# A change to a kernel

A Trainium2 kernel in raw Bass. Each change is traced through the code before it is run; then its result is given, and at the end why.

## The inputs

From the reference program:

~~~python
D_MODEL = 1024
BATCH = 1
SEQ = 256
DEPTH = 1
CTX_LEN = 256
GRID_W = 64
MIX_W = D_MODEL
F_W = MIX_W // 2
F_GROUPS = 4
F_GROUP_W = F_W // F_GROUPS
DN_W = MIX_W - F_W
DN_HEADS = 4
DK = DN_W // DN_HEADS
DV = DN_W // DN_HEADS
QK_W = DN_HEADS * DK
V_W = DN_HEADS * DV
CONV_CH = 2 * QK_W + V_W
W_IN = F_W + CONV_CH + V_W + 4 * DN_HEADS
CONV_K = 3
CHUNK = 64
N_GROUPS = 4
EXPERTS_PER_GROUP = 8
N_EXPERTS = N_GROUPS * EXPERTS_PER_GROUP
TOP_K = 2
D_EXPERT = D_MODEL // 2
MOE_BLOCK = 128
EPS = 1e-6
DEPTH_2 = 2
N_MEM = 256
ROPE_THETA = 500000.0
Q_BLOCK = 128
MLA_HEADS = 8
MLA_NOPE = 64
MLA_ROPE = 32
MLA_V = 64
MLA_Q_LORA = 384
MLA_KV_LORA = 256
SGU_GROUPS = 4
SGU_GROUP_DIM = 64
SGU_WIDTH = SGU_GROUPS * SGU_GROUP_DIM
SGU_CHUNK = 128
DIFF_HEADS = 4
DIFF_QK_DIM = 32
DIFF_V_DIM = 2 * DIFF_QK_DIM
DIFF_ROT = (2 * DIFF_QK_DIM) // 4 // 2
MIX_WIDTH = MLA_HEADS * MLA_V + SGU_WIDTH + DIFF_HEADS * DIFF_V_DIM
P_CQ = MLA_Q_LORA
P_CKV = MLA_KV_LORA
P_KR = MLA_ROPE
def setup_inputs(seed=0):
    out = dict(first_inputs(seed))
    for name, value in second_inputs(seed + 1).items():
        if name != "x":
            out[name + "_2"] = value
    return out
def setup_inputs(seed=0):
    import zlib
    import numpy as np
    out = dict(_drawn_inputs(seed))
    spreads = {}
    factors = {'c_ctx': 3.241,
     'b_mod': 3.002,
     'norm1_g': 4.751,
     'onorm_g': 5.153,
     'norm2_g': 4.104,
     'b_group': 34.559,
     'b_router': 6.402,
     'mla_cq_g_2': 8.0,
     'mla_ckv_g_2': 4.325,
     'diff_lam_k1_2': 3.22,
     'diff_lam_k2_2': 3.563,
     'ffn_conv_b_2': 5.746,
     'sgu_norm_g_2': 3.955,
     'sgu_b_s_2': 4.087,
     'diff_sub_g_2': 3.681}
    for name, (base, spread) in spreads.items():
        noise = np.random.default_rng([zlib.crc32(name.encode()), seed]).standard_normal(out[name].shape)
        drawn = base * np.exp(spread * noise) if base else spread * noise
        out[name] = jnp.asarray(drawn.astype(out[name].dtype))
    for name, factor in factors.items():
        out[name] = (out[name] * factor).astype(out[name].dtype)
    return out
~~~

## The kernel

This version passes the check below. Parts that the changes do not touch are left out, as marked.

~~~python
from contextlib import ExitStack
import concourse.bass as bass
from concourse import mybir
F32 = mybir.dt.float32
I32 = mybir.dt.int32
ALU = mybir.AluOpType
ACT = mybir.ActivationFunctionType
AX = mybir.AxisListType
P = 128
D = 1024
T = 256
TT = T // P
KC = D // P
# ... lines 14 to 19 left out
SLOT = 2048
SLOTS = 12
# ... lines 22 to 27 left out
LAYERS = 2
SLOTN = 64
PAIRS = NEXP // 2
# ... lines 31 to 38 stand in the diff
S_EXP = 6
PAIRED = [k for k in range(2, 1 + 6 * LAYERS) if k % 2 == 0 or k < 6 * LAYERS - 2]
C_FIRST = 2 * P + 16 + N_FREQ
S_PRE = S_MOD_A + S_IN + S_MOD_B + S_OUT
BASE = 4
# ... lines 44 to 48 left out
    at, out = 0, {}
# ... lines 50 to 63 left out
def constants():
    import numpy as np
    c = np.zeros((P, N_CST), np.float32)
    def put(name, a):
        o, n = CST[name]
        c[:, o:o + n] = np.asarray(a, np.float64).reshape(P, n)
# ... lines 70 to 84 left out
    put("invf", np.tile(np.concatenate([f1, f2]), (P, 1)))
    put("first4", np.tile(np.arange(4, 0, -1), (P, 1)))
    put("first8", np.tile(np.arange(8, 0, -1), (P, 1)))
    put("iota", np.tile(np.arange(SLOTN), (P, 1)))
    return c, np.ascontiguousarray(dft, np.float32)
def trunk_kernel(nc, stream, par_d, row_d, cst_d, dft_d, xc_d, mem_d, pos_d, sguw_d, out_d):
    ctx = ExitStack()
    with ctx:
        def sb(name, shape, dt=F32):
            return ctx.enter_context(nc.sbuf_tensor(name, shape, dt))
        def sem(name):
            return ctx.enter_context(nc.semaphore(name))
        ring = sb("ring", [P, SLOTS, SLOT])
        cst = sb("cst", [P, N_CST])
        par = sb("par", [P, N_PAR])
        row = sb("row", [P, N_ROW])
        xT = sb("xT", [P, KC, T])
        small = sb("small", [P, 1600])
# ... lines 103 to 108 stand in the diff
            for d in dims:
                n *= d
            v = t[:, at:at + n]
            if len(dims) == 2:
                v = v.rearrange("p (a b) -> p a b", a=dims[0])
            elif len(dims) == 3:
                v = v.rearrange("p (a b c) -> p a b c", a=dims[0], b=dims[1])
            return v
# ... lines 117 to 135 left out
        def bank(b, *dims):
            n = 1
            for d in dims:
                n *= d
            k = -(-n // 512)
            v = ps[:, b:b + k, :].rearrange("p a b -> p (a b)")[:, 0:n]
            if len(dims) == 2:
                v = v.rearrange("p (a b) -> p a b", a=dims[0])
            elif len(dims) == 3:
                v = v.rearrange("p (a b c) -> p a b c", a=dims[0], b=dims[1])
            return v
# ... lines 147 to 166 left out
        cvec, rst = S(36), S(TT)
# ... lines 168 to 174 left out
        r1v = S(7, TT)
# ... lines 176 to 182 left out
        def A(at, *dims):
            return view(arena, at, *dims)
# ... lines 185 to 234 left out
        sq = A(2048, KC, T)
# ... lines 236 to 267 left out
        memn, km = [view(ring[:, (BASE + LATE + n) % SLOTS, :], 0, KC, T) for n in range(2)]
        vm = view(ring[:, (BASE + LATE + 2) % SLOTS, :], 0, TT, D)
# ... lines 270 to 288 stand in the diff
        proj_ps, proj_ev = sem("proj_ps"), sem("proj_ev")
        conv_ok, act_ok = sem("conv_ok"), sem("act_ok")
        l2_sq, l2_ps = sem("l2_sq"), sem("l2_ps")
        gate_v, gate_a, gate_ps = sem("gate_v"), sem("gate_a"), sem("gate_ps")
# ... lines 293 to 299 left out
        vt_ok, ks_ps, r_ok, t2_ps, v2_ok, vc_ok, st_ps, s_ok = [
            sem("ch_" + n) for n in ("vtok", "ks", "r", "t", "v2", "v", "st", "s")]
# ... lines 302 to 308 stand in the diff
        y_ps, ylow_ok, tr_ps, yhigh_ok = sem("y_ps"), sem("ylow_ok"), sem("tr_ps"), sem("yhigh_ok")
        hidT_ok, selT_ok = sem("hidT_ok"), sem("selT_ok")
        selw_ps = sem("selw_ps")
        rank_dn = sem("rank_dn")
        full2 = [sem(f"slot_full_late{i}") for i in range(LATE)]
        late_ps, late_ev, memN_ok = sem("late_ps"), sem("late_ev"), sem("memN_ok")
        shB_ok, sh_ps = [sem("shift_" + n) for n in ("in", "ps")]
        xq_ok, xs_ps, xr_ok, xc_ok, hc_ok = [sem("norm_" + n) for n in ("sq", "sum", "root", "x", "h")]
        y_sum, yg_ok = sem("proj_y"), sem("proj_yg")
        xp_ok = sem("norm_pairs")
        cq_ok, cs_ps, cv_ok, sm_ok = sem("cv_sq"), sem("cv_sum"), sem("cv_ok"), sem("small_root")
        free2 = sem("slots_free_late")
# ... lines 321 to 323 left out
        sc_ps, max_ok, exp_ok, p_ok, pt_ps, pt_ev, o2_ps, o2_ev = [
            sem("at_" + n) for n in ("sc", "max", "exp", "p", "pt", "ptev", "o", "oev")]
# ... lines 326 to 331 stand in the diff
            return 12 * l + (u if u < 4 else 4 + (u - 4) // 2 if u < 12 else u - 4)
        def blocks(v):
            v = v.rearrange("p (c h m) -> p h c m", c=KC, h=2)
            return v[:, 0, 0:4], v[:, 0, 4:8], v[:, 1, 0:4], v[:, 1, 4:8]
        def products(b):
            return bank(b, 8, P)
        hs2 = A(6656, 4, 4, P)
        wq = [A(10752, 4, 4, P), A(2048, 4, 4, P)]
        def sums_at(l, part, n):
            return W_SUMS * l + SUMS_AT[part] + n
        def joins_at(l, part, n):
            return W_JOINS * l + JOINS_AT[part] + n
        def y_at(l, part, n):
            return Y_SUMS * l + Y_AT[part] + n
        def win_slot(l):
            return out_slot(l, 0) - 9 - (KV_HEADS[l] + 4) // 2
        def out_slot(l, k):
            return up_slot(l, 0) - (14, 4)[k] - (2 if l + 1 < LAYERS else 0)
        def up_slot(l, i):
            n = KV_START // 2
            for k in range(l + 1):
# ... lines 353 to 359 stand in the diff
        def _(sp):
            sp.dma_start(par[:, 0:N_FIRST], par_d[:, 0:N_FIRST]).then_inc(ld_first, 16)
            sp.dma_start(cst[:, 0:C_FIRST], cst_d[:, 0:C_FIRST]).then_inc(ld_first, 16)
            for n in (0, 1, 2, 3, 4, S_MOD_A, 5, 6, 7):
                sp.dma_start(ring[:, n, :], stream[n]).then_inc(full[n], 16)
            sp.dma_start(cst[:, C_FIRST:], cst_d[:, C_FIRST:]).then_inc(ld_cst, 16)
            sp.dma_start(row[:, :], row_d).then_inc(ld_cst, 16)
            sp.dma_start(ring[:, S_MOD_A + 1, :], stream[S_MOD_A + 1]).then_inc(full[S_MOD_A + 1], 16)
            sp.dma_start(par[:, N_FIRST:], par_d[:, N_FIRST:]).then_inc(ld_par, 16)
            for n in range(S_MOD_A + 2, SLOTS):
                sp.dma_start(ring[:, n, :], stream[n]).then_inc(full[n], 16)
            for n in range(SLOTS, S_PRE):
                sp.wait_ge(free, pre_slot(n) + 1 if n < SLOTS + BASE else n - BASE + 1)
                sp.dma_start(ring[:, pre_slot(n), :], stream[n]).then_inc(full[pre_slot(n)], 16)
            def moe_slot(j):
                return ring[:, (BASE + j) % SLOTS, :]
            for j in range(SLOTS):
                if j < SLOTS - BASE:
                    sp.wait_ge(o_ps, 2)
                else:
                    sp.wait_ge(free, S_PRE - SLOTS + j + 1)
                sp.dma_start(moe_slot(j), stream[S_PRE + j]).then_inc(full[(BASE + j) % SLOTS], 16)
            with sp.Fori(1, PAIRS) as i:
                for j in range(SLOTS):
                    sp.wait_ge(free, i * SLOTS + (S_PRE + j + 1 - SLOTS))
                    sp.dma_start(moe_slot(j), stream[i * SLOTS + (S_PRE + j)]).then_inc(full[(BASE + j) % SLOTS], 16)
            sp.wait_ge(rounds_ok, 1)
            rounds = sp.value_load(rounds_i[0:1, 0:1], min_val=1, max_val=T // SLOTN)
            with sp.If(rounds > 1):
                with sp.Fori(1, rounds) as r:
                    with sp.Fori(0, PAIRS) as i:
                        for j in range(SLOTS):
                            sp.wait_ge(free, r * S_MOE + i * SLOTS + (S_PRE + j + 1 - SLOTS))
                            sp.dma_start(moe_slot(j), stream[i * SLOTS + (S_PRE + j)]).then_inc(full[(BASE + j) % SLOTS], 16)
# ... lines 394 to 396 left out
            for j in range(LATE):
                sp.wait_ge(free, rounds * S_MOE + (S_PRE + j + 1 - SLOTS))
                sp.dma_start(late_slot(j), stream[S_PRE + S_MOE + j]).then_inc(full2[j], 16)
            with sp.Fori(0, n2 // LATE - 1) as r:
                for j in range(LATE):
                    sp.wait_ge(free2, r * LATE + (j + 1))
                    sp.dma_start(late_slot(j), stream[r * LATE + (S_PRE + S_MOE + LATE + j)]).then_inc(full2[j], 16)
            for m in range(n2 // LATE * LATE, n2):
                sp.wait_ge(free2, m - LATE + 1)
                sp.dma_start(late_slot(m % LATE), stream[S_PRE + S_MOE + m]).then_inc(full2[m % LATE], 16)
# ... lines 407 to 419 left out
        def _(pool):
            nc.gpsimd.memset(arena[:, 6144:12960], 0.0).then_inc(zeroed, 1)
            def tt(out, a, b, op=ALU.mult):
                return nc.gpsimd.tensor_tensor(out, a, b, op)
            steps = [0]
            def link(ins):
                steps[0] += 1
                ins.then_inc(pl_step, 1)
                pool.wait_ge(pl_step, steps[0])
# ... lines 429 to 432 left out
            pool.wait_ge(free, SLOTS)
# ... lines 434 to 463 left out
            def pair_sums(k):
                for c in (2, 4):
                    pool.wait_ge(xq_ok, 8 * k + c + 2)
                    i = tt(sq[:, 0:2, :], sq[:, 0:2, :], sq[:, c:c + 2, :], ALU.add)
# ... lines 468 to 474 stand in the diff
                    mem_gain(memn, 1)
# ... lines 476 to 483 left out
            def link(ins):
                reached(mark(ins))
            return link, mark, reached
        def new_signal(eng):
            counts = {}
            def signal(ins, s, wait=True):
                counts[s.name] = counts.get(s.name, 0) + 1
                ins.then_inc(s, 1)
                if wait:
                    eng.wait_ge(s, counts[s.name])
                return counts[s.name]
            return signal
        @block.tensor
        def _(pe):
# ... lines 498 to 501 left out
            def mm(out, lhsT, rhs, start=True, stop=True, inc=None, tr=False, skip=False):
                if tr:
                    i = nc.tensor.transpose(out, lhsT, rhs)
                else:
                    i = nc.tensor.matmul(out, lhsT, rhs, start=start, stop=stop, skip_group_check=skip)
                if inc is not None:
                    i.then_inc(inc, 1)
                elif pend[0]:
                    i.then_inc(free2 if late[0] else free, pend[0])
                    pend[0] = 0
                return i
            def arrive():
                n = pos[0]
                pos[0] += 1
                if late[0]:
                    pe.wait_ge(full2[n % LATE], 16 * (n // LATE + 1))
                    return BASE + n % LATE
                pe.wait_ge(full[pre_slot(n)], 16 * pre_turn(n))
                return pre_slot(n)
            def release():
                pend[0] += 1
# ... lines 523 to 535 left out
            def job_b(s, src, t0, lo, n, tiles=1, kc=KC, width=None):
                b = job_bank()
                for t in range(tiles):
                    for c in range(kc):
                        last = c == kc - 1
# ... lines 541 to 956 left out
            def gather():
                for c in range(KC):
                    for t in range(TT):
                        mm(bank(0, KC, P)[:, c, :], h2tok[:, t, c * P:c * P + P],
                           sel[:, t].rearrange("p e n -> p (e n)"), t == 0, t == 1,
                           inc=g_ps if c % 4 == 3 and t else None)
# ... lines 963 to 969 left out
            with pe.Fori(0, rounds) as r:
                with pe.Fori(0, PAIRS // 2) as i:
                    for q in range(2):
# ... lines 973 to 977 left out
                        for j in range(4):
# ... lines 979 to 981 left out
                            for c in range(KC):
                                if j == 0 and c % 4 == 0:
                                    pe.wait_ge(hG_ok, at(2, 1 + c // 4))
                                for e in range(2):
                                    last = c == KC - 1
# ... lines 987 to 996 left out
                        for k in range(4):
                            mm(bank(0, 4, P)[:, k, :], hid[:, k * P:k * P + P], ident, tr=True,
                               inc=tr_ps if k == 3 else None)
                        pe.wait_ge(swt_ok, at(1, 1))
                        pe.wait_ge(hG_ok, at(2, 4))
                        for t in range(TT):
                            mm(bank(1, T)[:, t * P:t * P + P], selw[:, t].rearrange("p e n -> p (e n)"), ident, tr=True,
                               inc=selw_ps if t else None)
# ... lines 1005 to 1031 left out
            def late_a(s, half, mov, h_at=None, within=None):
                b = late_bank()
                for c in range(KC):
                    if within and c == 2:
                        within()
                    if h_at is not None:
                        pe.wait_ge(hc_ok, h_at + c + 1)
                    mm(bank(b, T), wA(s, c, half), mov[:, c, :], c == 0, c == KC - 1, late_ps if c == KC - 1 else None)
            def late_b(s, src, toks, lo, n, kc=KC, width=None, within=None):
                b = late_bank()
                for i, t in enumerate(toks):
                    for c in range(kc):
                        if within and c == 2:
                            within()
                        last = c == kc - 1
# ... lines 1047 to 1050 left out
            def mem_kv(l, n, src=memn, wait=None, within=None):
                for _ in range(n):
# ... lines 1053 to 1063 left out
                    if j % 2:
                        release()
            def sums(k):
                for c in (0, 1, 6, 7) if k in PAIRED else range(KC):
                    if k in PAIRED and c < 2:
                        pe.wait_ge(xp_ok, PAIRED.index(k) + 1)
# ... lines 1070 to 1076 stand in the diff
                        one, two = (mov, wt) if flip else (wt, mov)
                        mm(products(b)[:, r, :], one[:, c, :], two[:, c, :], c == 0, c == 3, inc if c == 3 else None)
                product(0, a11, src[:, 0:4, 0:P])
                product(1, a12, src[:, 4:8, 0:P])
                pe.wait_ge(wsum_ok, ready)
# ... lines 1082 to 1087 stand in the diff
                l, o = (k - 2) // 6, (k - 2) % 6 // 2
                assert pos[0] == out_slot(l, o)
                for n in range(4):
                    s = arrive()
                    if n in (1, 2):
                        seven((5, 2)[n - 1], s, src, hs, ws[n - 1], sums_at(l, ("mix", "mem")[o], n + 1), y_sum)
                        release()
# ... lines 1095 to 1118 left out
            for l in range(LAYERS):
# ... lines 1120 to 1154 left out
                def turn(k):
# ... lines 1156 to 1158 left out
                    if k < 2:
                        for c in range(2):
                            for t in range(TT):
                                mm(bank(b, 2, T)[:, c, t * P:t * P + P],
                                   dt_[:, t, k * 256 + c * P:k * 256 + c * P + P], ident, tr=True,
                                   inc=tq_ps if c and t else None)
                    else:
                        src = qt if k < 6 else kc
                        for hh in range(2):
                            hd = 2 * ((k - 2) % 4) + hh
                            for t in range(TT):
                                mm(bank(b, 2, T)[0:MLA_D, hh, t * P:t * P + P],
                                   src[:, t, hd * MLA_D:hd * MLA_D + MLA_D], ident, tr=True,
                                   inc=tq_ps if hh and t else None)
# ... lines 1173 to 1230 left out
                def turn_out(k):
                    pe.wait_ge(ot_ok, 2 * l + k + 1)
                    b = late_bank()
                    for c in range(2):
                        for t in range(TT):
                            mm(bank(b, 2, T)[:, c, t * P:t * P + P], (ob, ot)[k][:, t, c * P:c * P + P], ident, tr=True,
                               inc=late_ps if c and t else None)
                pe.wait_ge(ld_sgu, 16 * (l + 1))
                pe.wait_ge(ln_ok, 3 * l + 2)
                for t in range(TT):
                    for g in range(4):
                        mm(bank(2, TT * 4, 64)[:, 4 * t + g, :], sguw[:, g, :], zt[:, t, 256 + 64 * g:256 + 64 * g + 64],
                           inc=mix_ps if t and g == 3 else None)
# ... lines 1244 to 1305 left out
                for k in range(4):
# ... lines 1307 to 1311 left out
                    else:
                        if k:
                            pe.wait_ge(cb_ok, joins_at(l, "q", 2))
# ... lines 1315 to 1334 left out
                def up_first():
# ... lines 1336 to 1339 left out
                    for w in range(2):
                        s = arrive()
                        for half in range(2):
                            for c in range(KC):
                                last = c == KC - 1
                                if ahead and w + half == 0:
                                    pe.wait_ge(xq_ok, 8 * (n0 + 4) + c + 1)
                                elif half == 0 and w == int(ahead):
                                    pe.wait_ge(hc_ok, h0 + 16 + c + 1)
# ... lines 1349 to 1352 left out
                        release()
                def up(i):
                    assert pos[0] == up_slot(l, i)
                    for w in range(2):
                        s = arrive()
                        n = joins_at(l, "ffn", 2 * (i - 1) + w)
                        if i > 1:
# ... lines 1360 to 1383 stand in the diff
                    sums(n0 + 5)
        @block.scalar
        def _(act):
# ... lines 1387 to 1390 left out
            signal = new_signal(act)
# ... lines 1392 to 1400 left out
            def squares(dst, src, after=None):
# ... lines 1402 to 1404 left out
                A_(dst, src, ACT.Square).then_inc(sq_ok, 1)
            def evac_squares(y):
                norms[0] += 1
                for j in range(KC):
                    b = take()
                    i = A_(sq[:, j, :], bank(b, T), ACT.Square)
                    if j == KC - 1:
                        i.then_inc(sq_ok, 1)
# ... lines 1413 to 1415 left out
            def norm_root(dst=rs[:, 0:T]):
                act.wait_ge(ss_ps, norms[0])
# ... lines 1418 to 1422 left out
            A_(sqA[:, :, 0:T], ctxT, ACT.Square).then_inc(sq_ok, 1)
# ... lines 1424 to 1611 left out
            A_(memsq, memN, ACT.Square).then_inc(mem_sq, 1)
# ... lines 1613 to 1637 left out
            for i, t in enumerate((1, 0)):
                act.wait_ge(o_ps, i + 1)
                A_(sqo[:, t], bank(t, H1, P), ACT.Square).then_inc(o_sq, 1)
# ... lines 1641 to 1644 left out
            for c in range(KC):
                act.wait_ge(proj_ev, 22 + c)
# ... lines 1647 to 1659 stand in the diff
                with act.Fori(0, PAIRS // 2) as i:
                    for q in range(2):
# ... lines 1662 to 1682 left out
            def x_squares(x_at, g=None):
                for c in range(KC):
                    act.wait_ge(xc_ok, x_at + c + 1)
                    if g is not None:
                        nc.scalar.mul(xg[:, c, :], xT[:, c, :], g[:, c:c + 1])
                    A_(sq[:, c, :], xT[:, c, :], ACT.Square).then_inc(xq_ok, 1)
            def x_root(k):
                act.wait_ge(xs_ps, k + 1)
# ... lines 1691 to 1703 stand in the diff
                    i.then_inc(yg_ok, 1)
            def gap(k, x_at, l):
                x_root(k)
                if l < LAYERS:
                    evac_kv(l, KV_GAP[0] + 1)
                x_squares(x_at, PR(f"ffn_pre{l - 1}") if l == LAYERS else None)
                if l < LAYERS:
# ... lines 1711 to 1721 left out
            for l in range(LAYERS):
# ... lines 1723 to 1732 left out
                act.wait_ge(cb_ok, joins_at(l, "win", 1))
                A_(sq[:, 0:5, :], cv, ACT.Square).then_inc(cq_ok, 1)
# ... lines 1735 to 1845 left out
                for i in range(FFN_PAIRS):
                    f = FFN_PAIRS * l + i
                    q = i % 2
                    if i == 0:
# ... lines 1850 to 1855 stand in the diff
                            act.wait_ge(cb_ok, joins_at(l, "ffn", 2 * (i - 1) + k // 2 + 1))
                        a = A_(ca[:, q, k, :], cb[:, q, k, :] if i else bank(2 + k // 2, 2, T)[:, k % 2, :], ACT.Identity,
                               bias=PR(f"fbias{l}")[:, ch:ch + 1], scale=PR(f"fconv{l}", 3, 44)[:, 1, ch:ch + 1])
                    a.then_inc(tap_ok, 1)
                    act.wait_ge(conv2_ok, f + 1)
                    A_(ca[:, q, 0:2, :], ca[:, q, 0:2, :], ACT.Gelu_apprx_tanh).then_inc(gelu_ok, 1)
# ... lines 1862 to 1866 left out
            for n in range(2):
                act.wait_ge(xc_ok, 16 + 24 * LAYERS - 4 + 4 * n)
# ... lines 1869 to 1871 left out
        def _(dve):
            V = nc.vector
            link, mark, reached = new_step(dve, v_step)
            signal = new_signal(dve)
            MUL, ADD, SUB, MAX = ALU.mult, ALU.add, ALU.subtract, ALU.max
            def tt(out, a, b, op=MUL):
                return V.tensor_tensor(out, a, b, op)
# ... lines 1879 to 1902 left out
            for k in range(2):
                dve.wait_ge(sq_ok, k + 1)
# ... lines 1905 to 2123 left out
            for c in range(KC):
# ... lines 2125 to 2144 left out
                if c > 1:
                    dve.wait_ge(sq_ok, c + 2)
                    i = tt(sq[:, 0, :], sq[:, 0, :], sq[:, c - 1, :], ADD)
                    if c < KC - 1:
                        link(i)
                    else:
# ... lines 2151 to 2157 stand in the diff
                i = stt(logits[:, t, :], bank(7, 76)[:, 4 + 36 * t:40 + 36 * t], rst[:, t:t + 1], cvec)
            link(i)
# ... lines 2160 to 2171 left out
            first_max(r8b, m1, r8a, r8c, "first8", 8)
            link(stt(r8a, r8b, NEG, r8a))
            first_max(r8c, m2, r8a, r8c, "first8", 8)
            link(tt(r8a, r8b, r8c, ADD))
            for t in range(TT):
                i = tt(routed[:, t, :].rearrange("p (g e) -> p g e", g=4), over(r4b[:, t, :], [P, 4, 8], 2),
# ... lines 2178 to 2184 stand in the diff
            def pair(v, at):
                return v[:, :, at].unsqueeze(3).to_broadcast([P, TT, 2, SLOTN])
# ... lines 2187 to 2194 left out
            signal(V.tensor_copy(rounds_i[:, :], rounds_f[:, 0:1]), rounds_ok)
            def shifted(p, k):
                tt(hG[:, p, 4 * k:4 * k + 4, :], bank(k, 4, P),
                   over(mods[:, 3 * KC + 4 * k:3 * KC + 4 * k + 4, 0], [P, 4, P], 2), ADD).then_inc(hG_ok, 1)
# ... lines 2199 to 2205 stand in the diff
            link(V.reciprocal(w1, w1))
            link(tt(w2, w1, dd))
# ... lines 2208 to 2245 left out
            def scaled(dst, k, g, done):
                x_rstd(k)
                for c in range(KC):
                    stt(dst[:, c, :], xT[:, c, :], g[:, c:c + 1], rs[:, 0:T], MUL, MUL).then_inc(done, 1)
            def add_scaled(y, k, m):
                x_rstd(k)
                dve.wait_ge(yg_ok, 4 * m + 4)
# ... lines 2253 to 2263 left out
            for l in range(LAYERS):
# ... lines 2265 to 2267 left out
                def token_sums(v, to=hs):
                    b11, b21, b12, b22 = v[:, 0:4, 0:P], v[:, 4:8, 0:P], v[:, 0:4, P:T], v[:, 4:8, P:T]
# ... lines 2270 to 2273 left out
                def weight_sums(n, to):
                    dve.wait_ge(full2[n % LATE], 16 * (n // LATE + 1))
                    a11, a12, a21, a22 = blocks(ring[:, (BASE + n % LATE) % SLOTS, :])
                    link(tt(to[:, 0], a21, a22, ADD))
                    tt(to[:, 2], a11, a21, SUB)
                    link(tt(to[:, 1], to[:, 0], a11, SUB))
                    tt(to[:, 3], a12, to[:, 1], SUB).then_inc(wsum_ok, 1)
                def halves(v):
                    return v.rearrange("p (a t) -> p a t", a=2)
                def join(b, low, high, w):
                    m = products(b)
                    two = [P, 2, P]
                    u = halves(ub[:, w])
                    link(V.tensor_copy(first_p[:, w], m[:, 0, :]))
                    link(tt(low, over(first_p[:, w], two), m[:, 1:3, :], ADD))
                    link(tt(u, over(low[:, 1], two), m[:, 5:7, :], ADD))
                    tt(low[:, 1], u[:, 0], m[:, 3, :], ADD)
                    tt(high, over(u[:, 1], two), m[:, 4:6, :], ADD).then_inc(cb_ok, 1)
# ... lines 2292 to 2314 left out
                def rotate(x1, x2, c, s, o1, o2, t, put=None):
# ... lines 2316 to 2319 left out
                    put = put or (lambda v: v)
# ... lines 2321 to 2417 left out
                def out_sums(v, o):
# ... lines 2419 to 2422 left out
                    for n in range(2):
                        dve.wait_ge(y_sum, y_at(l, ("mix", "mem")[o], n + 2))
# ... lines 2425 to 2430 left out
                dve.wait_ge(hc_ok, 24 * l + 16)
# ... lines 2432 to 2434 left out
                for u in range(12, 16):
                    if u < 14:
                        dve.wait_ge(y_sum, y_at(l, "q", u - 11))
# ... lines 2438 to 2444 left out
                if l + 1 == LAYERS:
                    dve.wait_ge(up_ps, (UP_SUMS + 1) * l + 1)
                    tt(bank(2, 2, T), bank(2, 2, T), over(rs[:, 0:T], [P, 2, T])).then_inc(hc_ok, 1)
                fw = PR(f"fconv{l}", 3, 44)
                def side_taps(i):
                    q = i % 2
                    dve.wait_ge(tap_ok, FFN_PAIRS * l + i + 1)
                    for side in range(2):
                        for k in range(4):
                            ch = 2 * i + k % 2 + 22 * (k // 2)
                            src = cb[:, q, k, :] if i else bank(2 + k // 2, 2, T)[:, k % 2, :]
                            dst = ca[:, q, k, 1:T] if side == 0 else ca[:, q, k, 0:T - 1]
                            src = src[:, 0:T - 1] if side == 0 else src[:, 1:T]
                            ins = stt(dst, src, fw[:, 2 * side, ch:ch + 1], dst)
# ... lines 2459 to 2483 stand in the diff
def tiles(w, n):
    k, m = w.shape
    return w.reshape(k // 128, 128, m // n, n).transpose(2, 1, 0, 3).reshape(m // n, 128, -1)
def kernel(**inputs):
    import numpy as np
    import concourse.bacc as bacc
# ... lines 2490 to 2492 left out
    at = [0]
    def put(t):
        stream[at[0]:at[0] + t.shape[0], :, :t.shape[2]] = t
        at[0] += t.shape[0]
# ... lines 2497 to 2506 left out
        put(np.stack([tiles(w, 512) for w in a["w_down"][0, pair]], 1).reshape(4, P, SLOT))
    put(tiles(a["mem_w_kv_2"][0], 256)[:KV_START // 2])
    for l in range(LAYERS):
# ... lines 2510 to 2513 left out
        win, kv = tiles(wp, 256), tiles(a["mem_w_kv_2"][l], 256)
# ... lines 2515 to 2519 left out
        put(kv[6:])
        put(tiles(a["mem_w_q_2"][l], 256))
        put(tiles(a["mem_w_o_2"][l], 256))
        if l + 1 < LAYERS:
            ahead = tiles(a["mem_w_kv_2"][l + 1], 256)
            put(ahead[:2])
        up, down = tiles(a["ffn_w_up_2"][l], 256), a["ffn_w_down_2"][l]
# ... lines 2527 to 2535 stand in the diff
    par = np.zeros((P, N_PAR), np.float32)
# ... lines 2537 to 2570 left out
    arrays = {
        "stream": stream, "par": par, "row": row, "cst": cst, "dft": dft,
        "xc": np.stack([chan(a["ctx"][0]), chan(a["x"][0])]),
        "mem": chan(a["mem_2"][0]),
# ... lines 2575 to 2581 stand in the diff
        args.append(nc.dram_tensor(k, v.shape, mybir.dt.from_np(v.dtype), kind="ExternalInput").ap())
    out = nc.dram_tensor("out_y", (P, KC, T), F32, kind="ExternalOutput").ap()
# ... lines 2584 to 2587 left out
~~~

## The check

Each version is built for the chip and then run in the instruction-level simulator with its race detector on. The run must end, and the outputs must be finite and agree with the reference within bounds. A version can fail by a data race, a semaphore race, a deadlock, NaN or inf, wrong values, a read of memory that it has not written, or a refusal by the build. The simulator fills memory that was never written with NaN and refuses most reads of bytes that still belong to an earlier tile.

## Change 1, to the kernel above

~~~diff
--- before.py
+++ after.py
@@ -31,8 +31,8 @@
 FFN_PAIRS = DFF // 256
 LATE = 9
 UP_SUMS = 2 * (FFN_PAIRS - 1)
-W_SUMS, SUMS_AT = UP_SUMS + 15, {"win": 0, "mix": 5, "q": 8, "mem": 11, "ffn": 14}
-W_JOINS, JOINS_AT = UP_SUMS + 10, {"win": 0, "mix": 4, "q": 6, "mem": 8, "ffn": 10}
+W_SUMS, SUMS_AT = UP_SUMS + 15 + FFN_PAIRS, {"win": 0, "mix": 5, "q": 8, "mem": 11, "ffn": 14}
+W_JOINS, JOINS_AT = UP_SUMS + 14, {"win": 0, "mix": 4, "q": 6, "mem": 8, "ffn": 10, "down": 10 + UP_SUMS}
 Y_SUMS, Y_AT = 18, {"win": 0, "mix": 4, "q": 8, "mem": 10, "ffn": 14}
 KV_START, KV_HEADS, KV_GAP = 4, (8, 4), (1, 2, 1)
 S_MOD_A, S_MOD_B, S_IN, S_OUT = 8, 16, 10, 4
@@ -103,6 +103,7 @@
         ipos = sb("ipos", [P, TT], I32)
         rounds_i = sb("rounds_i", [P, 1], I32)
         arena = sb("arena", [P, 21504])
+        extra = sb("extra", [P, 4096])
         ps = ctx.enter_context(nc.psum_tensor("ps", [P, 8, 512], F32))
         def view(t, at, *dims):
             n = 1
@@ -270,19 +271,24 @@
         qm = A(12800, KC, T)
         cat2, yb2 = A(8704, KC, T), A(6656, KC, T)
         ca = A(8704, 2, 4, T)
-        fT = A(10752, 2, 2, T)
+        f_all = [A(6656 + 512 * i, 2, T) for i in range(4)] + [A(10752 + 512 * i, 2, T) for i in range(2)] \
+            + [view(extra, 512 * i, 2, T) for i in range(5)]
+        f_sums = [view(extra, 2560 + 512 * i, 4, P) for i in range(3)]
         xg = A(8704, KC, T)
         warm = S(1)
         hs = A(11776, 4, 4, P)
         ws = [A(13824 + 2048 * w, 4, 4, P) for w in range(2)]
         cb = A(17920, 2, 4, T)
         ub, first_p = A(19968, 2, T), A(20480, 2, P)
+        wf = [ws[1], A(2048, 4, 4, P), ws[0]]
+        ffn_out = A(17920, KC, T)
+        down_order = (2, 3, 0, 1)
         ld_first, ld_par, ld_cst, ld_x, ld_mem, ld_dft, ld_sgu, out_done = [
             sem(n) for n in ("ld_first", "ld_par", "ld_cst", "ld_x", "ld_mem", "ld_dft", "ld_sgu", "out_done")]
         full = [sem(f"slot_full{i}") for i in range(SLOTS)]
         free = sem("slots_free")
         v_step, a_step, zeroed = sem("v_step"), sem("a_step"), sem("zeroed")
-        sq_ok, ss_ps, x_ok = sem("sq_ok"), sem("ss_ps"), sem("x_ok")
+        sq_ok, ss_ps = sem("sq_ok"), sem("ss_ps")
         root_ok = sem("root_ok")
         first_v, first_a, mod_ps, mods_ok = sem("first_v"), sem("first_a"), sem("mod_ps"), sem("mods_ok")
         modrow_ok, modt_ps = sem("modrow_ok"), sem("modt_ps")
@@ -302,7 +308,6 @@
         aq_ok, qe_ok = sem("q_aq"), sem("q_e")
         o_ps, o_sq, osum_ok, o_ok = [
             sem("o_" + n) for n in ("ps", "sq", "sum", "ok")]
-        rt_v, rt_a = sem("rt_v"), sem("rt_a")
         gu_ps, sg_ok, hid_ok, moe_ps = sem("gu_ps"), sem("sg_ok"), sem("hid_ok"), sem("moe_ps")
         tok_ps, rank_ps, zeros_ok, rounds_ok = sem("tok_ps"), sem("rank_ps"), sem("zeros_ok"), sem("rounds_ok")
         sel_ok, swt_ok, g_ps, hG_ok = sem("sel_ok"), sem("swt_ok"), sem("g_ps"), sem("hG_ok")
@@ -326,6 +331,7 @@
         ln_ok, mix_ps, ob_ok = sem("ln_ok"), sem("mix_ps"), sem("ob_ok")
         ot_ok = sem("ot_ok")
         memn_ok = sem("memn_ok")
+        dn_ps, third_ok = sem("ffn_down"), sem("ffn_third")
         up_ps, tap_ok, conv2_ok, gelu_ok, f_ok, wsum_ok, cb_ok = [
             sem("ffn_" + n) for n in ("up", "tap", "conv", "gelu", "f", "sums", "joined")]
         def outs_at(l, u):
@@ -353,7 +359,21 @@
                 n += 23 + (KV_HEADS[k] + 4) // 2 + (2 if k + 1 < LAYERS else 0)
                 if k < l:
                     n += 3 * FFN_PAIRS + 2
-            return n + (3 * i - 1 if i else 0)
+            return n + 2 * i
+        def ffn_slot(l, n):
+            return up_slot(l, 1) + n
+        def down_blocks(v):
+            v = v.rearrange("p (k h q m) -> p h k q m", k=2, h=2, q=4)
+            return v[:, 0, 0], v[:, 0, 1], v[:, 1, 0], v[:, 1, 1]
+        def ffn_blocks(l, n):
+            slot = ring[:, (BASE + ffn_slot(l, n) % LATE) % SLOTS, :]
+            return (blocks if n < UP_SUMS else down_blocks)(slot)
+        def up_done(l, n):
+            return (UP_SUMS + 1) * l + n + 2 + l // (LAYERS - 1)
+        def down_done(l, i):
+            return (FFN_PAIRS - 2) * l + i + 1
+        def third_at(l, n):
+            return (UP_SUMS + FFN_PAIRS) * l + n + 1
         turn_bank = (1, 3, 4, 1)
         block = ctx.enter_context(nc.Block())
         @block.sync
@@ -468,7 +488,33 @@
                     if c == 2:
                         link(i)
                 i.then_inc(xp_ok, 1)
+            def ffn(l):
+                def third(n):
+                    j = ffn_slot(l, n)
+                    pool.wait_ge(full2[j % LATE], 16 * (j // LATE + 1))
+                    if n == 0:
+                        pool.wait_ge(hc_ok, 24 * l + 24)
+                    elif 3 <= n < UP_SUMS + 3:
+                        pool.wait_ge(up_ps, up_done(l, n - 3))
+                    elif n >= UP_SUMS + 3:
+                        pool.wait_ge(dn_ps, down_done(l, n - UP_SUMS - 3))
+                    a11, a12, a21, a22 = ffn_blocks(l, n)
+                    tt(wf[n % 3][:, 2], a11, a21, ALU.subtract).then_inc(third_ok, 1)
+                for n in range(3):
+                    third(n)
+                for i in range(FFN_PAIRS):
+                    if i:
+                        third(2 * i + 1)
+                        third(2 * i + 2)
+                    f = FFN_PAIRS * l + i
+                    pool.wait_ge(gelu_ok, f + 1)
+                    pool.wait_ge(conv2_ok, f + 1)
+                    tt(f_all[i], ca[:, i % 2, 0:2, :], ca[:, i % 2, 2:4, :]).then_inc(f_ok, 1)
+                for n in range(UP_SUMS + 3, UP_SUMS + FFN_PAIRS):
+                    third(n)
             for k in PAIRED:
+                if k % 6 == 0:
+                    ffn(k // 6 - 1)
                 pair_sums(k)
                 if k == 3:
                     pool.wait_ge(late_ps, LATE_JOBS["kv_end0"])
@@ -1070,7 +1116,7 @@
                     else:
                         pe.wait_ge(xq_ok, 8 * k + c + 1)
                     mm(bank(3, T), ones, sq[:, c, :], c == 0, c == KC - 1, xs_ps if c == KC - 1 else None)
-            def seven(b, s, src, hsum, wsum, ready, done, flip=False):
+            def seven(b, s, src, hsum, wsum, ready, done, flip=False, third=None):
                 a11, a12, a21, a22 = blocks(ring[:, s % SLOTS, :])
                 def product(r, wt, mov, inc=None):
                     for c in range(4):
@@ -1082,6 +1128,8 @@
                 product(4, a22, hsum[:, 3])
                 product(5, wsum[:, 0], hsum[:, 0])
                 product(2, wsum[:, 1], hsum[:, 1])
+                if third is not None:
+                    pe.wait_ge(third_ok, third)
                 product(6, wsum[:, 2], hsum[:, 2])
                 product(3, wsum[:, 3], src[:, 4:8, P:T], done)
             def out_proj(k, src, chunk_ready):
@@ -1360,24 +1408,44 @@
                             pe.wait_ge(cb_ok, n - 1)
                         elif w:
                             pe.wait_ge(conv2_ok, FFN_PAIRS * l + 1)
-                        seven(2 * w, s, h, hs, ws[w], sums_at(l, "ffn", 2 * (i - 1) + w + 2), up_ps)
+                        at = 2 * (i - 1) + w
+                        seven(2 * w, s, h, hs, wf[at % 3], sums_at(l, "ffn", at + 2), up_ps, third=third_at(l, at))
                         release()
-                def down(i):
-                    f = FFN_PAIRS * l + i
-                    s = arrive()
-                    pe.wait_ge(f_ok, f + 1)
-                    for o in range(KC):
-                        for k in range(2):
-                            mm(bank(4 + o // 2, 2, T)[:, o % 2, :],
-                               ring[:, s % SLOTS, k * 1024 + o * P:k * 1024 + o * P + P], fT[:, i % 2, k, :],
-                               i == 0 and k == 0 and o % 2 == 0, False, skip=True,
-                               inc=y_sum if i == FFN_PAIRS - 1 and k and o % 2 else None)
-                    release()
+                def down(steps):
+                    slots = [arrive() for _ in steps]
+                    for i, s in zip(steps, slots):
+                        assert BASE + (ffn_slot(l, UP_SUMS + i)) % LATE == s
+                    tail = len(steps) > 1
+                    def product(i, s, r, p):
+                        at = UP_SUMS + i
+                        a11, a12, a21, a22 = down_blocks(ring[:, s % SLOTS, :])
+                        f, fs, w = f_all[i], f_sums[i % 3], wf[at % 3]
+                        wt, mov = {0: (a11, f[:, 0, 0:P]), 1: (a12, f[:, 1, 0:P]), 2: (w[:, 1], fs[:, 1]),
+                                   3: (w[:, 3], f[:, 1, P:T]), 4: (a22, fs[:, 3]), 5: (w[:, 0], fs[:, 0]),
+                                   6: (w[:, 2], fs[:, 2])}[r]
+                        last = r == 3 and (tail or p == down_order[3])
+                        mm(products(2 * p)[:, r, :], wt[:, p, :], mov, i == 0 and r in (0, 4), False, skip=True,
+                           inc=None if not last else dn_ps if not tail else y_sum if i == steps[-1] else None)
+                    def sums_ready(i):
+                        pe.wait_ge(wsum_ok, sums_at(l, "ffn", UP_SUMS + i + 2))
+                        pe.wait_ge(third_ok, third_at(l, UP_SUMS + i))
+                    for i in steps:
+                        pe.wait_ge(f_ok, FFN_PAIRS * l + i + 1)
+                        sums_ready(i)
+                    for p in down_order:
+                        if steps[0] == 0 and p < 2:
+                            pe.wait_ge(cb_ok, joins_at(l, "ffn", UP_SUMS - 1 + p))
+                        for i, s in zip(steps, slots):
+                            for r in (0, 1, 4, 5, 2, 6, 3):
+                                product(i, s, r, p)
+                    for _ in steps:
+                        release()
                 up_first()
-                for i in range(FFN_PAIRS):
-                    if i + 1 < FFN_PAIRS:
-                        up(i + 1)
-                    down(i)
+                for i in range(1, FFN_PAIRS):
+                    up(i)
+                for i in range(FFN_PAIRS - 2):
+                    down([i])
+                down([FFN_PAIRS - 2, FFN_PAIRS - 1])
                 if l + 1 < LAYERS:
                     gap(n0 + 5, l + 1)
                 else:
@@ -1647,13 +1715,13 @@
                 A_(sq[:, c, :], xT[:, c, :], ACT.Square).then_inc(sq_ok, 1)
             act.wait_ge(ss_ps, 2)
             root(rst, bank(7, TT), D).then_inc(root_ok, 1)
-            act.wait_ge(x_ok, 1)
+            act.wait_ge(gate_v, 4)
             for t in range(TT):
                 act.wait_ge(tok_ps, t + 1)
                 A_(h2tok[:, t, :], bank(3 + 2 * t, D), ACT.Copy, scale=rst[:, t:t + 1]).then_inc(norm_ok, 1)
-            act.wait_ge(rt_v, 1)
+            act.wait_ge(gate_v, 5)
             A_(r4a, r4a, ACT.Exp)
-            A_(r1v[:, 2], r1v[:, 2], ACT.Exp).then_inc(rt_a, 1)
+            A_(r1v[:, 2], r1v[:, 2], ACT.Exp).then_inc(gate_a, 1)
             act.wait_ge(rounds_ok, 1)
             rounds = act.value_load(rounds_i[0:1, 0:1], min_val=1, max_val=T // SLOTN)
             with act.Fori(0, rounds) as r:
@@ -1691,13 +1759,22 @@
                 root(rs[:, 0:T], bank(3, T), D).then_inc(xr_ok, 1)
             def y_squares(m, y, g):
                 A_(warm, C("ones")[:, 0:1], ACT.Sqrt)
+                if m % 3 == 2:
+                    for k, p in enumerate(down_order):
+                        act.wait_ge(cb_ok, joins_at(m // 3, "down", k + 1))
+                        A_(sq[:, 2 * k:2 * k + 2, :], ffn_out.rearrange("p (h q) t -> p q h t", h=2)[:, p], ACT.Square)\
+                            .then_inc(xq_ok, 2)
+                        for c in (p, p + 4):
+                            i = nc.scalar.mul(y[:, c, :], ffn_out[:, c, :], g[:, c:c + 1])
+                        i.then_inc(yg_ok, 1)
+                    return
                 for n in range(4):
-                    joined = n in (1, 2) and m % 3 < 2
+                    joined = n in (1, 2)
                     out = cb[:, 0, 2 * n - 2:2 * n, :] if joined else bank(4 + n, 2, T)
                     if joined:
                         act.wait_ge(cb_ok, joins_at(m // 3, ("mix", "mem")[m % 3], n))
                     else:
-                        act.wait_ge(y_sum, y_at(m // 3, ("mix", "mem", "ffn")[m % 3], n + 1))
+                        act.wait_ge(y_sum, y_at(m // 3, ("mix", "mem")[m % 3], n + 1))
                     A_(sq[:, 2 * n:2 * n + 2, :], out, ACT.Square).then_inc(xq_ok, 2)
                     for c in (2 * n, 2 * n + 1):
                         i = nc.scalar.mul(y[:, c, :], out[:, c % 2, :], g[:, c:c + 1])
@@ -1850,6 +1927,8 @@
                         act.wait_ge(up_ps, (UP_SUMS + 1) * l + 1 + l // (LAYERS - 1))
                         if l + 1 == LAYERS:
                             act.wait_ge(hc_ok, 24 * LAYERS + 1)
+                    elif i > 1:
+                        act.wait_ge(f_ok, f - 1)
                     for k in range(4):
                         ch = 2 * i + k % 2 + 22 * (k // 2)
                         if i and k % 2 == 0:
@@ -2151,7 +2230,7 @@
                         i.then_inc(ha_ok, 1)
             dve.wait_ge(root_ok, roots[0] + 1)
             roots[0] += 1
-            signal(V.reciprocal(rst, rst), x_ok)
+            signal(V.reciprocal(rst, rst), gate_v)
             m, den, m1, m2, w1, w2, dd = r1v[:, 0], r1v[:, 1], r1v[:, 3], r1v[:, 4], r1v[:, 5], r1v[:, 6], r1v[:, 2]
             lg, le = logits[:, :, 0:4], logits[:, :, 4:36]
             for t in range(TT):
@@ -2178,7 +2257,7 @@
                        over(r8a[:, t, :], [P, 4, 8]))
             signal(i, zeros_ok)
             link(tt(r4a, lg, col(m, 4), SUB))
-            signal(tt(dd, m2, m1, SUB), rt_v)
+            signal(tt(dd, m2, m1, SUB), gate_v)
             dve.wait_ge(rank_ps, 1)
             link(tt(rank, bank(2, 96)[:, 0:64].rearrange("p (t e) -> p t e", t=TT), routed))
             link(ts(rank, rank, -1.0, ADD))
@@ -2199,7 +2278,7 @@
             for k in range(2):
                 dve.wait_ge(g_ps, 1 + k)
                 shifted(0, k)
-            dve.wait_ge(rt_a, 1)
+            dve.wait_ge(gate_a, 4)
             link(V.tensor_reduce(den, r4a, axis=AX.X, op=ADD))
             link(ts(w1, dd, 1.0, ADD))
             link(tt(w1, w1, den))
@@ -2459,25 +2538,41 @@
                         if side == 0:
                             link(ins)
                     signal(ins, conv2_ok, False)
+                def slot_sums(n):
+                    j = ffn_slot(l, n)
+                    if n >= UP_SUMS + 3:
+                        dve.wait_ge(dn_ps, down_done(l, n - UP_SUMS - 3))
+                    if n >= UP_SUMS:
+                        i = n - UP_SUMS
+                        dve.wait_ge(f_ok, FFN_PAIRS * l + i + 1)
+                        v, to = f_all[i], f_sums[i % 3]
+                        b11, b21, b12, b22 = v[:, 0, 0:P], v[:, 1, 0:P], v[:, 0, P:T], v[:, 1, P:T]
+                        link(tt(to[:, 0], b12, b11, SUB))
+                        tt(to[:, 2], b22, b12, SUB)
+                        link(tt(to[:, 1], b22, to[:, 0], SUB))
+                        tt(to[:, 3], b21, to[:, 1], SUB)
+                    dve.wait_ge(full2[j % LATE], 16 * (j // LATE + 1))
+                    a11, a12, a21, a22 = ffn_blocks(l, n)
+                    to = wf[n % 3]
+                    link(tt(to[:, 0], a21, a22, ADD))
+                    link(tt(to[:, 1], to[:, 0], a11, SUB))
+                    tt(to[:, 3], a12, to[:, 1], SUB).then_inc(wsum_ok, 1)
                 dve.wait_ge(hc_ok, 24 * l + 24)
                 token_sums(h)
-                for w in range(2):
-                    weight_sums(up_slot(l, 1) + w, ws[w])
+                for n in range(3):
+                    slot_sums(n)
                 for i in range(FFN_PAIRS):
-                    f = FFN_PAIRS * l + i
-                    more = 0 < i < FFN_PAIRS - 1
                     if i:
                         for w in range(2):
-                            dve.wait_ge(up_ps, (UP_SUMS + 1) * l + 2 * i + w + l // (LAYERS - 1))
+                            dve.wait_ge(up_ps, up_done(l, 2 * (i - 1) + w))
                             join(2 * w, halves(cb[:, i % 2, 2 * w, :]), halves(cb[:, i % 2, 2 * w + 1, :]), w)
-                    if more:
-                        weight_sums(up_slot(l, i + 1), ws[0])
+                            slot_sums(2 * i + 1 + w)
                     side_taps(i)
-                    if more:
-                        weight_sums(up_slot(l, i + 1) + 1, ws[1])
-                    dve.wait_ge(gelu_ok, f + 1)
-                    dve.wait_ge(conv2_ok, f + 1)
-                    tt(fT[:, i % 2], ca[:, i % 2, 0:2, :], ca[:, i % 2, 2:4, :]).then_inc(f_ok, 1)
+                for n in range(UP_SUMS + 3, UP_SUMS + FFN_PAIRS):
+                    slot_sums(n)
+                for k, p in enumerate(down_order):
+                    dve.wait_ge(y_sum, y_at(l, "ffn", k + 1))
+                    join(2 * p, halves(ffn_out[:, p, :]), halves(ffn_out[:, p + 4, :]), k % 2)
                 add_scaled(yb, n0 + 5, 3 * l + 2)
 def rows_of(v, k):
     return v.reshape(-1, k, 128).transpose(2, 0, 1).reshape(128, -1)
@@ -2527,9 +2622,7 @@
         down = down.reshape(FFN_PAIRS, 2, P, D).transpose(0, 2, 1, 3).reshape(FFN_PAIRS, P, 2 * D)
         for i in range(FFN_PAIRS):
             put(np.stack([up[i], up[FFN_PAIRS + i]]))
-            if i:
-                put(down[i - 1:i])
-        put(down[FFN_PAIRS - 1:])
+        put(down)
         if l + 1 < LAYERS:
             put(ahead[2:4])
     assert at[0] == S_ALL
@@ -2575,7 +2668,7 @@
         "pos": a["positions_2"].reshape(TT, P).T,
         "sguw": a["sgu_w_s_2"].transpose(0, 3, 1, 2),
     }
-    nc = bacc.Bacc("TRN2", target_bir_lowering=False, num_devices=1)
+    nc = bacc.Bacc("TRN2", target_bir_lowering=False, num_devices=1, dynamic_dma_scratch_size=1024)
     args = []
     arrays = {"in_" + k: np.ascontiguousarray(v) for k, v in arrays.items()}
     for k, v in arrays.items():
~~~

### Trace

1. Hunks in order.
- Constants: `W_SUMS` +11 per layer, `W_JOINS` +4, new key "down".
- Buffers: `extra` [P,4096] (16 KiB), `f_all`, `f_sums`, `wf`, `ffn_out` (A(17920), the bytes of `cb`), `down_order = (2, 3, 0, 1)`.
- Semaphores: `x_ok`, `rt_v`, `rt_a` go, `gate_v`/`gate_a` stand in; `dn_ps`, `third_ok` are new.
- Helpers: `up_slot` becomes n+2i; `ffn_slot`, `down_blocks`, `up_done`, `down_done`, `third_at`.
- Pool: `ffn(l)` makes `wf[..][:, 2]` and the gated product.
- PE: `seven` waits for `third`; `down` becomes seven products over banks 0-7.
- ACT: gate counts, `y_squares` for m%3==2, a wait on `f_ok`.
- DVE: `slot_sums`, four final joins.
- Host: `put(down)` after all ups; `dynamic_dma_scratch_size=1024`.

2. Counts. The `22 * (k // 2)` in the taps and `f_all` of 4+2+5 give FFN_PAIRS=11, so UP_SUMS=20. Sums: token sums are number 15, slot n is `sums_at(..., n + 2)`=16+n, and n=0..30 ends at 46 = 20+15+11. Joins: 10+20+4=34. `third_ok`: 3 + 20 (n=3..22) + 8 (n=23..30) = 31 per layer, matching `third_at`. `dn_ps`: i=0..8, nine, matching `(FFN_PAIRS - 2) * l`. `y_sum`: four from the tail step i=10. All agree.

3. Stream. Up pair 0 takes 2 slots, pairs 1..10 take 20, down takes 11: 33 as before. `ffn_slot(l, 20+i)` = up_slot(l,0)+22+i, which is `pos` when `down` arrives there. The asserts hold.

4. Reuse of `wf`. Is `wf[n % 3]` overwritten while PE reads slot n-3? In the DVE loop, `slot_sums(2 * i + 1 + w)` follows the wait on `up_done(l, 2*(i-1)+w)`, which is exactly n-3. For n=23, `down_done(l, 0)` covers slot 20; for n=30, i=7 covers slot 27. Pool has the same waits. `f_sums[i % 3]` is guarded by the same i-3. The final pair uses 29%3=2 and 30%3=0, so `wf[1]` (A(2048), the bytes of `sq`) was last read at i=8, before any tail `y_sum`. ACT's new squares into `sq` are therefore behind those reads. Closed.

5. `ca` and f. The product moved from DVE to Pool; could ACT rewrite `ca[:, q]` early? At i, `act.wait_ge(f_ok, f - 1)` is the count of product i-2. Closed. `f_all[6..10]` take `extra` 0..2560 and `f_sums` 2560..4096, so the tensor is exactly filled. Every f is written by Pool before `f_ok`, which both DVE and PE wait on.

6. Arithmetic. `down_blocks` gives a11=(h0,k0), a12=(h0,k1), a21=(h1,k0), a22. The product table pairs S1·T1 in 5, S2·T2 in 2, S3·T3 in 6, S4·B22 in 3 and A22·(B21−T2) in 4. `join` builds outputs p and p+4. Products accumulate linearly over i. `start` is set at i==0 for r=0 (bank 2p) and r=4 (bank 2p+1), each the first issued in its bank. The Trainium skill's PSUM page says `first_mm` clears the whole bank's bits, and later matmuls overwrite where bits are clear, so r=1,2,3 and 5,6 start correctly.

7. Deadlock. Pool at i waits for up(i), then gelu i. PE up(i+1) needs thirds 2i and 2i+1; the latter follows `f_all[i-1]`, which depends only on pair i-1. `slot_sums(20..22)` want f_ok for pairs 0..2 at i=9,10, already done. No cycle shows. A pending release after the last up is attached to the first matmul of down 0, whose slot is within nine.

8. Space. Known tensors: 98304+86016+8192+6400+16384 = 215296 bytes. With 224 KiB less 1024 = 228352, 13056 remain for `cst`, `par`, `row` and the rest; formerly 14080 remained after a 16 KiB scratch. The widths of the rest are left out, so the total cannot be formed. The earlier counts of `gate_v` and `gate_a` are also left out.

9. PSUM banks at the start of down. p=0 and p=1 use banks 0-3, shared with the up joins. The waits `joins_at(l, "ffn", UP_SUMS - 1 + p)` give 19 and 20 joins, the last users of banks 0-1 and 2-3. Closed.

10. PSUM banks at the end of down. After `down([9, 10])` the last layer's PE runs `sums(n0 + 5)`, k=12, which writes `bank(3, T)`. Has DVE finished bank 3? Its last reader is the join of p=1: `products(2)` is banks 2-3, with r=4..6 in bank 3, read by `m[:, 5:7, :]` and `m[:, 4:6, :]`. In `down_order` p=1 is the fourth join, k=3.

11. What PE waits for. k=12 is in `PAIRED`, so c=0 waits only `xp_ok`. Pool raises it after `xq_ok` reaches `8 * k + c + 2` with c=4, i.e. 8k+6. `y_squares` adds 2 per pair: p=2 gives 2, p=3 gives 4, p=0 gives 6. The third pair waits `joins_at(m // 3, "down", 3)`, three joins. Only c=6, waiting 8k+7, needs the fourth join, and by then c=0 and c=1 have already been written to bank 3 (c=0 with start).

12. Could something else order them? `y_sum` goes from PE to DVE only. PE's `cb_ok` waits stop at the up joins. In `out_proj` the join at bank 2 is n=2, so its completion is inside 8k+6; putting p=1 last removes that cover. After the third `cb_ok`, ACT squares and Pool adds while DVE runs the fourth join, with nothing ordering that join before the matmul. The PSUM page says a TensorE write with a VectorE access in the same bank and quadrant is a collision, and the write could also destroy products 4 and 5.

13. Layer 0 goes through PE's `gap`, whose body is left out. Layer 1 has the printed direct call, so the fault stands there regardless.

14. The counts, slot reuse, arithmetic and waits for the new third sums close. What remains is the norm sum writing bank 3 with only three of four joins known complete, while the fourth join reads that bank. A race detector should report this missing order first; wrong values are only a possible consequence, and space is unresolved but grows by just 1 KiB net.

Verdict before the run: it fails with a data race (chance of passing: 9 in 100).

### Result

The version failed with a data race.

~~~text
PsumBankConflict: PSUM bank conflict (core 0): PE WRITE(ps) and the earlier DVE READ(ps) both use PSUM bank 0, partitions 0-31, and nothing orders them: the earlier instruction is DVE instruction #1247 and engine PE is only synchronized with DVE instructions through #1235.
Prior Instruction I-10334 : DVE TensorTensor wait:S[v_step]>=548 out=[dt.float32@arena_set+17920:[[21504, 128], [1, 256]]] in=[dt.float32@arena_set+20480:[[21504, 128], [0, 2], [1, 128]], dt.float32@ps_set+128:[[4096, 128], [1, 256]]] op=AluOpType.add  update:S[v_step]++1
Current Instruction I-4803 :  PE Matmult out=[dt.float32@ps_set:[[4096, 128], [1, 256]]] in=[dt.float32@ring_set+2048:[[24576, 128], [1, 256]], dt.float32@ring_set+14336:[[24576, 128], [1, 128]]] start_tensor_calc=True stop_tensor_calc=False tile_size=(128, 128) tile_position=(0, 0)  update:S[slots_free_late]+=2
~~~

## Trying a fix

PE Matmult I-4803 starts bank 0 from `ring_set+2048`, the slot of `memn`, and adds 2 to `slots_free_late`, the two releases of `down([FFN_PAIRS - 2, FFN_PAIRS - 1])`. So it is likely the first `mem_kv` product in layer 0's left-out `gap`. DVE #1247 reads bank 0 into `arena_set+17920`: the second instruction of the third final join, p=0. PE's knowledge ends at #1235, which five instructions per join place at the last `wsum_ok`. The change moved the output into banks 0-7 and added joins that PE never awaits. Steps 10 to 12 found the same omission at bank 3, with a later writer. PE needs all four joins before any later write; one wait right after the tail serves both `gap` and the direct `sums(n0 + 5)`.

~~~diff
--- before.py
+++ after.py
@@ -1447,4 +1447,5 @@
                     down([i])
                 down([FFN_PAIRS - 2, FFN_PAIRS - 1])
+                pe.wait_ge(cb_ok, joins_at(l, "down", 4))
                 if l + 1 < LAYERS:
                     gap(n0 + 5, l + 1)
~~~

The count is 34 per layer, exactly the end of the fourth final join, so later writes to banks 0-3 follow every join read in both layers. Those joins need only the four `y_sum` increments already issued by PE, and no withheld release feeds them, so no deadlock shows. The left-out place of `yb` could still overlap operands of the unfinished tail, and other parts of `gap` are unseen; that is the main remaining risk. Chance of passing: 83 in 100.

The patched version passed the check.

The run bears out that the missing order was PE's wait; the patched version was not run on a chip. The patch cures the fault in both layers, giving up overlap with the last join: a bank 0 write needs only three joins, so "PE needs all four joins before any later write" overstates. "PE never awaits" is also false: layer 1's `joins_at(l, "q", 2)`, count 42, covers layer 0's four, only too late. Naming `mem_kv` rests on left-out lines.

## Why change 1 failed

The rule is the message's: two engines on one bank and quadrant must be ordered. Before the change the down sums used banks 4-7, and PE's wait on `f_ok` for the last pair followed DVE's last up joins, so banks 0-3 were free. The PSUM page agrees, and says the hardware neither stalls nor arbitrates, so an overlap on a chip raises an error and spoils data, and an early write destroys unread products.

The trace in hindsight. The forecast of a data race was right. The pair named was another: bank 3 in `sums`, not bank 0 in the matmul after the tail. Steps 10 to 12 decided it, and the root is shared: PE goes on with joins open. That bank 3 race looks real (no run showed it); the patched version's wait covers it too.

Step 12, "`y_sum` goes from PE to DVE only", is false: ACT waits on it in `y_squares` for n=0 and 3 of mix and mem. The argument survives. Step 11, "Only c=6", is false: c=7, which waits for 8k+8, needs the fourth join as well. Step 14, "report this missing order first", is false: bank 0 came first. Step 13 set layer 0 aside over left-out lines, where the failure lay. The result settles step 8: the build found space.

To carry over. When an accumulation is widened to PSUM banks that the next phase reuses, list PE's first writes after it and check that each bank's last reader is ordered before the write there, directly or through another engine. Changing the evacuation order changes which readers an existing count covers.
